# The waits at the head of the pooling band matmuls on the tensor engine (layer 1, multiscale pool)

A Trainium2 kernel in raw Bass, reviewed for correctness before it was run.

## The reference

~~~python
import jax
import jax.numpy as jnp
from jax import lax
import numpy as np
D_MODEL = 1024
BATCH = 1
SEQ = 256
DEPTH = 4
DEC_BATCH = 8
DEC_SEQ = 8
PAST_LEN = 2048
PAGE_SIZE = 128
N_MIXERS = 4
EPS = 1e-6
CHUNK = 128
D_A = D_MODEL
A_GROUPS = 8
A_GDIM = D_A // A_GROUPS
POOL_WINDOWS = (2, 4, 8, 16)
POOL_GROUPS = len(POOL_WINDOWS)
POOL_GDIM = D_MODEL // POOL_GROUPS
POOL_BUF = max(POOL_WINDOWS) - 1
D_C = D_MODEL
CONV_WIDTH = 31
CONV_BUF = CONV_WIDTH - 1
GDN_HEADS = 8
GDN_DK = 128
GDN_DV = 128
GDN_CONV = 4
GDN_BUF = GDN_CONV - 1
GDN_QKV = GDN_HEADS * (2 * GDN_DK + GDN_DV)
GDN_CHUNK = 64
D_FF = 2816
FFN_CONV = 3
FFN_BUF = FFN_CONV - 1
N_A = (DEPTH + 3) // 4
N_B = (DEPTH + 2) // 4
N_C = (DEPTH + 1) // 4
N_D = DEPTH // 4
kernel_name = 'hybrid_chunkmlp_pool_conformer_gdn_step'
F32 = jnp.float32
def rmsnorm(x, g):
    xf = x.astype(F32)
    y = xf * lax.rsqrt(jnp.mean(xf * xf, axis=-1, keepdims=True) + EPS)
    return y.astype(x.dtype) * g
def layernorm(x, g, b):
    xf = x.astype(F32)
    mu = jnp.mean(xf, axis=-1, keepdims=True)
    var = jnp.mean(jnp.square(xf - mu), axis=-1, keepdims=True)
    return ((xf - mu) * lax.rsqrt(var + EPS)).astype(x.dtype) * g + b
def l2norm(x):
    xf = x.astype(F32)
    return (xf * lax.rsqrt(jnp.sum(xf * xf, axis=-1, keepdims=True) + EPS)).astype(x.dtype)
def causal_dwconv(x, buf, w):
    k, c = w.shape
    t = x.shape[1]
    xp = jnp.concatenate([buf.astype(x.dtype), x], axis=1)
    y = lax.conv_general_dilated(xp, w[:, None, :].astype(x.dtype), window_strides=(1,),
                                 padding='VALID', dimension_numbers=('NWC', 'WIO', 'NWC'),
                                 feature_group_count=c)
    return y, xp[:, t:]
def chunk_mlp(h, start_pos, w_in, b_in, ln_g, ln_b, w_s, b_s, w_out):
    bsz, t, _ = h.shape
    u, v = jnp.split(jax.nn.gelu(h @ w_in + b_in), 2, axis=-1)
    v = layernorm(v, ln_g, ln_b)
    n_chunks = -(-t // CHUNK)
    vp = jnp.pad(v, ((0, 0), (0, n_chunks * CHUNK - t), (0, 0)))
    vp = vp.reshape(bsz, n_chunks, CHUNK, A_GROUPS, A_GDIM)
    causal = jnp.tril(jnp.ones((CHUNK, CHUNK), dtype=bool))
    ws = jnp.where(causal, w_s, 0.0)
    mixed = jnp.einsum('gij,bnjgc->bnigc', ws, vp) + b_s.T[None, None, :, :, None]
    mixed = mixed.reshape(bsz, n_chunks * CHUNK, D_A)[:, :t]
    last_start = ((start_pos + t - 1) // CHUNK) * CHUNK - start_pos
    return (u * mixed) @ w_out, v[:, last_start:]
def multiscale_pool(h, buf, start_pos, w_grp, scale):
    bsz, t, _ = h.shape
    hp = jnp.concatenate([buf.astype(h.dtype), h], axis=1)
    cs = jnp.pad(jnp.cumsum(hp.astype(F32), axis=1), ((0, 0), (1, 0), (0, 0)))
    pos = start_pos + jnp.arange(t)
    outs = []
    for gi, win in enumerate(POOL_WINDOWS):
        sl = slice(gi * POOL_GDIM, (gi + 1) * POOL_GDIM)
        hi = cs[:, POOL_BUF + 1:POOL_BUF + 1 + t, sl]
        lo = cs[:, POOL_BUF + 1 - win:POOL_BUF + 1 - win + t, sl]
        cnt = jnp.minimum(pos + 1, win).astype(F32)[None, :, None]
        outs.append((hi - lo) / cnt)
    pooled = jnp.concatenate(outs, axis=-1).astype(h.dtype) - h
    pooled = pooled.reshape(bsz, t, POOL_GROUPS, POOL_GDIM)
    y = jnp.einsum('btgc,gcd->btgd', pooled, w_grp).reshape(bsz, t, D_MODEL) * scale
    return y, hp[:, t:]
def conformer_conv(h, buf, w_pw1, b_pw1, w_dw, b_dw, ln_g, ln_b, w_pw2, b_pw2):
    a, gt = jnp.split(h @ w_pw1 + b_pw1, 2, axis=-1)
    z = a * jax.nn.sigmoid(gt)
    z, new_buf = causal_dwconv(z, buf, w_dw)
    z = jax.nn.silu(layernorm(z + b_dw, ln_g, ln_b))
    return z @ w_pw2 + b_pw2, new_buf
def chunk_gated_delta(q, k, v, g, beta, s0):
    bsz, t, nh, _ = q.shape
    dv = v.shape[-1]
    c = GDN_CHUNK if t >= GDN_CHUNK else t
    n = -(-t // c)
    pad = n * c - t
    def blocks(a):
        a = jnp.pad(a.astype(F32), ((0, 0), (0, pad)) + ((0, 0),) * (a.ndim - 2))
        a = a.reshape((bsz, n, c) + a.shape[2:])
        return jnp.moveaxis(a, (1, 3), (0, 2))
    qb, kb, vb, gb, bb = blocks(q), blocks(k), blocks(v), blocks(g), blocks(beta)
    gc = jnp.cumsum(gb, axis=-1)
    incl = jnp.tril(jnp.ones((c, c), dtype=bool))
    strict = jnp.tril(jnp.ones((c, c), dtype=bool), k=-1)
    decay = jnp.exp(jnp.where(incl, gc[..., :, None] - gc[..., None, :], -jnp.inf))
    k_beta = kb * bb[..., None]
    lmat = jnp.where(strict, jnp.einsum('nbhid,nbhjd->nbhij', k_beta, kb) * decay, 0.0)
    rhs = jnp.concatenate([vb * bb[..., None], k_beta * jnp.exp(gc)[..., None]], axis=-1)
    sol = lax.linalg.triangular_solve(lmat + jnp.eye(c, dtype=F32), rhs, left_side=True,
                                      lower=True, unit_diagonal=True)
    u, w = sol[..., :dv], sol[..., dv:]
    qk = jnp.where(incl, jnp.einsum('nbhid,nbhjd->nbhij', qb, kb) * decay, 0.0)
    def step(s, xs):
        q_c, k_c, u_c, w_c, g_c, qk_c = xs
        v_new = u_c - jnp.einsum('bhck,bhkv->bhcv', w_c, s)
        o_c = (jnp.einsum('bhck,bhkv->bhcv', q_c * jnp.exp(g_c)[..., None], s)
               + jnp.einsum('bhij,bhjv->bhiv', qk_c, v_new))
        g_last = g_c[..., -1]
        s = (s * jnp.exp(g_last)[..., None, None]
             + jnp.einsum('bhck,bhcv->bhkv', k_c * jnp.exp(g_last[..., None] - g_c)[..., None], v_new))
        return s, o_c
    s_final, o = lax.scan(step, s0.astype(F32), (qb, kb, u, w, gc, qk))
    o = jnp.moveaxis(o, (0, 2), (1, 3)).reshape(bsz, n * c, nh, dv)[:, :t]
    return o.astype(q.dtype), s_final.astype(s0.dtype)
def gated_deltanet(h, conv_buf, s0, w_qkv, w_conv, w_ab, dt_bias, a_log, w_g, o_norm_g, w_out):
    bsz, t, _ = h.shape
    qkv, new_buf = causal_dwconv(h @ w_qkv, conv_buf, w_conv)
    qkv = jax.nn.silu(qkv)
    hk = GDN_HEADS * GDN_DK
    q = l2norm(qkv[..., :hk].reshape(bsz, t, GDN_HEADS, GDN_DK)) * (GDN_DK ** -0.5)
    k = l2norm(qkv[..., hk:2 * hk].reshape(bsz, t, GDN_HEADS, GDN_DK))
    v = qkv[..., 2 * hk:].reshape(bsz, t, GDN_HEADS, GDN_DV)
    ab = (h @ w_ab).astype(F32)
    beta = jax.nn.sigmoid(ab[..., :GDN_HEADS])
    g = -jnp.exp(a_log.astype(F32)) * jax.nn.softplus(ab[..., GDN_HEADS:] + dt_bias.astype(F32))
    o, s_new = chunk_gated_delta(q, k, v, g, beta, s0)
    gate = jax.nn.silu(h @ w_g).reshape(bsz, t, GDN_HEADS, GDN_DV)
    o = rmsnorm(o, o_norm_g) * gate
    return o.reshape(bsz, t, GDN_HEADS * GDN_DV) @ w_out, new_buf, s_new
def conv_ffn(h, buf, w_up, w_dw, b_dw, w_down):
    a, b = jnp.split(h @ w_up, 2, axis=-1)
    a, new_buf = causal_dwconv(a, buf, w_dw)
    return (jax.nn.silu(a + b_dw) * b) @ w_down, new_buf
def trunk(x, start_pos, pool_buf, conv_buf, gdnc_buf, gdns, ffn_buf, p):
    chunk_v, pool_new, conv_new, gdnc_new, gdns_new, ffn_new = [], [], [], [], [], []
    for i in range(DEPTH):
        j = i // N_MIXERS
        kind = i % N_MIXERS
        h = rmsnorm(x, p['norm_mix_g'][i])
        if kind == 0:
            y, vr = chunk_mlp(h, start_pos, p['a_w_in'][j], p['a_b_in'][j], p['a_ln_g'][j],
                              p['a_ln_b'][j], p['a_w_s'][j], p['a_b_s'][j], p['a_w_out'][j])
            chunk_v.append(vr)
        elif kind == 1:
            y, nb = multiscale_pool(h, pool_buf[j], start_pos, p['b_w_grp'][j], p['b_scale'][j])
            pool_new.append(nb)
        elif kind == 2:
            y, nb = conformer_conv(h, conv_buf[j], p['c_w_pw1'][j], p['c_b_pw1'][j], p['c_w_dw'][j],
                                   p['c_b_dw'][j], p['c_ln_g'][j], p['c_ln_b'][j],
                                   p['c_w_pw2'][j], p['c_b_pw2'][j])
            conv_new.append(nb)
        else:
            y, nb, ns = gated_deltanet(h, gdnc_buf[j], gdns[j], p['d_w_qkv'][j], p['d_w_conv'][j],
                                       p['d_w_ab'][j], p['d_dt_bias'][j], p['d_a_log'][j],
                                       p['d_w_g'][j], p['d_o_norm_g'][j], p['d_w_out'][j])
            gdnc_new.append(nb)
            gdns_new.append(ns)
        x = x + y
        h = rmsnorm(x, p['norm_ffn_g'][i])
        y, fb = conv_ffn(h, ffn_buf[i], p['f_w_up'][i], p['f_w_dw'][i], p['f_b_dw'][i], p['f_w_down'][i])
        ffn_new.append(fb)
        x = x + y
    x = rmsnorm(x, p['norm_final_g'])
    return (x, jnp.stack(chunk_v), jnp.stack(pool_new), jnp.stack(conv_new), jnp.stack(gdnc_new),
            jnp.stack(gdns_new), jnp.stack(ffn_new))
def setup_inputs(seed: int = 0) -> dict:
    key = jax.random.key(seed)
    ks = list(jax.random.split(key, 48))
    def nrm(shape, scale):
        return scale * jax.random.normal(ks.pop(), shape, F32)
    def gain(shape):
        return 1.0 + nrm(shape, 0.05)
    D = D_MODEL
    H = GDN_HEADS
    dt = jnp.exp(jax.random.uniform(ks.pop(), (N_D, H), F32, np.log(1e-3), np.log(1e-1)))
    a_init = jax.random.uniform(ks.pop(), (N_D, H), F32, 1.0, 16.0)
    return {
        'x_prompt': nrm((BATCH, SEQ, D), 1.0),
        'x_sample': nrm((DEC_BATCH, DEC_SEQ, D), 1.0),
        'state_pool': nrm((N_B, DEC_BATCH, POOL_BUF, D), 1.0),
        'state_conv': nrm((N_C, DEC_BATCH, CONV_BUF, D_C), 0.5),
        'state_gdn_conv': nrm((N_D, DEC_BATCH, GDN_BUF, GDN_QKV), 1.0),
        'state_gdn_S': nrm((N_D, DEC_BATCH, H, GDN_DK, GDN_DV), 0.3),
        'state_ffn_conv': nrm((DEPTH, DEC_BATCH, FFN_BUF, D_FF), 1.0),
        'norm_mix_g': gain((DEPTH, D)),
        'norm_ffn_g': gain((DEPTH, D)),
        'norm_final_g': gain((D,)),
        'a_w_in': nrm((N_A, D, 2 * D_A), D ** -0.5),
        'a_b_in': nrm((N_A, 2 * D_A), 0.02),
        'a_ln_g': gain((N_A, D_A)),
        'a_ln_b': nrm((N_A, D_A), 0.02),
        'a_w_s': nrm((N_A, A_GROUPS, CHUNK, CHUNK), CHUNK ** -0.5),
        'a_b_s': gain((N_A, A_GROUPS, CHUNK)),
        'a_w_out': nrm((N_A, D_A, D), 0.5 * D_A ** -0.5),
        'b_w_grp': nrm((N_B, POOL_GROUPS, POOL_GDIM, POOL_GDIM), POOL_GDIM ** -0.5),
        'b_scale': 0.3 + nrm((N_B, D), 0.05),
        'c_w_pw1': nrm((N_C, D, 2 * D_C), D ** -0.5),
        'c_b_pw1': nrm((N_C, 2 * D_C), 0.02),
        'c_w_dw': nrm((N_C, CONV_WIDTH, D_C), CONV_WIDTH ** -0.5),
        'c_b_dw': nrm((N_C, D_C), 0.02),
        'c_ln_g': gain((N_C, D_C)),
        'c_ln_b': nrm((N_C, D_C), 0.02),
        'c_w_pw2': nrm((N_C, D_C, D), 0.5 * D_C ** -0.5),
        'c_b_pw2': nrm((N_C, D), 0.02),
        'd_w_qkv': nrm((N_D, D, GDN_QKV), D ** -0.5),
        'd_w_conv': nrm((N_D, GDN_CONV, GDN_QKV), 0.5),
        'd_w_ab': nrm((N_D, D, 2 * H), 0.5 * D ** -0.5),
        'd_dt_bias': dt + jnp.log(-jnp.expm1(-dt)),
        'd_a_log': jnp.log(a_init),
        'd_w_g': nrm((N_D, D, H * GDN_DV), D ** -0.5),
        'd_o_norm_g': gain((N_D, GDN_DV)),
        'd_w_out': nrm((N_D, H * GDN_DV, D), 0.5 * (H * GDN_DV) ** -0.5),
        'f_w_up': nrm((DEPTH, D, 2 * D_FF), D ** -0.5),
        'f_w_dw': nrm((DEPTH, FFN_CONV, D_FF), FFN_CONV ** -0.5),
        'f_b_dw': nrm((DEPTH, D_FF), 0.02),
        'f_w_down': nrm((DEPTH, D_FF, D), 0.5 * D_FF ** -0.5),
    }
def reference(x_prompt, x_sample, state_pool, state_conv, state_gdn_conv, state_gdn_S, state_ffn_conv,
              norm_mix_g, norm_ffn_g, norm_final_g,
              a_w_in, a_b_in, a_ln_g, a_ln_b, a_w_s, a_b_s, a_w_out,
              b_w_grp, b_scale,
              c_w_pw1, c_b_pw1, c_w_dw, c_b_dw, c_ln_g, c_ln_b, c_w_pw2, c_b_pw2,
              d_w_qkv, d_w_conv, d_w_ab, d_dt_bias, d_a_log, d_w_g, d_o_norm_g, d_w_out,
              f_w_up, f_w_dw, f_b_dw, f_w_down):
    p = dict(norm_mix_g=norm_mix_g, norm_ffn_g=norm_ffn_g, norm_final_g=norm_final_g,
             a_w_in=a_w_in, a_b_in=a_b_in, a_ln_g=a_ln_g, a_ln_b=a_ln_b, a_w_s=a_w_s, a_b_s=a_b_s,
             a_w_out=a_w_out, b_w_grp=b_w_grp, b_scale=b_scale,
             c_w_pw1=c_w_pw1, c_b_pw1=c_b_pw1, c_w_dw=c_w_dw, c_b_dw=c_b_dw, c_ln_g=c_ln_g,
             c_ln_b=c_ln_b, c_w_pw2=c_w_pw2, c_b_pw2=c_b_pw2,
             d_w_qkv=d_w_qkv, d_w_conv=d_w_conv, d_w_ab=d_w_ab, d_dt_bias=d_dt_bias, d_a_log=d_a_log,
             d_w_g=d_w_g, d_o_norm_g=d_o_norm_g, d_w_out=d_w_out,
             f_w_up=f_w_up, f_w_dw=f_w_dw, f_b_dw=f_b_dw, f_w_down=f_w_down)
    bp = x_prompt.shape[0]
    dt = x_prompt.dtype
    (y_prompt, p_chunk_v, p_pool, p_conv, p_gdn_conv, p_gdn_S, p_ffn) = trunk(
        x_prompt, 0,
        jnp.zeros((N_B, bp, POOL_BUF, D_MODEL), dt),
        jnp.zeros((N_C, bp, CONV_BUF, D_C), dt),
        jnp.zeros((N_D, bp, GDN_BUF, GDN_QKV), dt),
        jnp.zeros((N_D, bp, GDN_HEADS, GDN_DK, GDN_DV), dt),
        jnp.zeros((DEPTH, bp, FFN_BUF, D_FF), dt), p)
    (y_sample, s_chunk_v, s_pool, s_conv, s_gdn_conv, s_gdn_S, s_ffn) = trunk(
        x_sample, PAST_LEN, state_pool, state_conv, state_gdn_conv, state_gdn_S, state_ffn_conv, p)
    return (y_prompt, y_sample, p_chunk_v, s_chunk_v, p_pool, s_pool, p_conv, s_conv,
            p_gdn_conv, s_gdn_conv, p_gdn_S, s_gdn_S, p_ffn, s_ffn)
_drawn_inputs = setup_inputs
def setup_inputs(seed=0):
    import zlib
    import numpy as np
    out = dict(_drawn_inputs(seed))
    spreads = {}
    factors = {'a_ln_b': 2.744, 'c_b_dw': 4.032, 'c_ln_b': 7.648, 'd_o_norm_g': 4.71, 'f_b_dw': 4.227}
    for name, (base, spread) in spreads.items():
        noise = np.random.default_rng([zlib.crc32(name.encode()), seed]).standard_normal(out[name].shape)
        drawn = base * np.exp(spread * noise) if base else spread * noise
        out[name] = jnp.asarray(drawn.astype(out[name].dtype))
    for name, factor in factors.items():
        out[name] = (out[name] * factor).astype(out[name].dtype)
    return out
~~~

## The kernel before

This version passed the check below.

Parts that the change does not touch are left out, as marked.

~~~python
from contextlib import ExitStack
import concourse.bass as bass
from concourse import mybir
F32 = mybir.dt.float32
F32R = mybir.dt.float32r
ACT = mybir.ActivationFunctionType
ALU = mybir.AluOpType
P = 128
D = 1024
KT = D // P
SEQ, NB, DEC = 256, 8, 8
NT = SEQ + NB * DEC
DEPTH = 4
DFF = 2816
FT = DFF // P
PARTS = ((0, 6), (6, 11), (11, 17), (17, 22))
EPS = 1e-6
SLOTS = 4
ARENA = 10984
CONVW = 31
PETAPS = (12, 12, 12, 12, 12, 12, 12, 14)
POOLW = (2, 4, 8, 16)
CHUNK = 64
CHUNKS = SEQ // CHUNK
TW = 3 * P
HEADS = 8
UNIT = KT * P
def padded(h):
    return h + SEQ + NB * (h + DEC)
FW, PW, CW, QW = padded(2), padded(15), padded(30), padded(3)
# ... lines 31 to 38 left out
COL, NCOL = _columns()
PHASES = []
# ... lines 41 to 51 left out
UNITS = _u
# ... lines 53 to 83 left out
def trunk_kernel(nc, t, out, layers=DEPTH):
    ctx = ExitStack()
    with ctx:
        def sb(name, shape, dt=F32):
            return ctx.enter_context(nc.sbuf_tensor(name, shape, dt))
        def sem(name):
            return ctx.enter_context(nc.semaphore(name))
        bank = [ctx.enter_context(nc.psum_tensor(f"bank{i}", [P, 512], F32)) for i in range(8)]
# ... lines 92 to 97 left out
        X = sb("X", [P, KT * NT])
# ... lines 99 to 107 left out
        R = sb("R", [P, NT])
# ... lines 109 to 122 left out
        M = sb("M", [P, ARENA])
# ... lines 124 to 142 left out
        band_steps, band_ready, band_scaled = sem("band_steps"), sem("band_ready"), sem("band_scaled")
        x_turned, xT_ready, p_turned, pT_ready = sem("x_turned"), sem("xT_ready"), sem("p_turned"), sem("pT_ready")
        colsum_done, colstd_ready = sem("colsum_done"), sem("colstd_ready")
        r_ready, pool_state = sem("r_ready"), sem("pool_state")
# ... lines 147 to 200 left out
        BW = 2 * P + 16 + 2 * NB * DEC
# ... lines 202 to 226 left out
        SS = two(NB * P)
# ... lines 228 to 231 left out
        WQ = two(2 * NT)
        VN = two(CHUNKS * P)
# ... lines 234 to 241 left out
        VX = bx
# ... lines 243 to 251 left out
        scr_g = nc.dram_tensor("scr_g", [HEADS, 2, NT], F32).ap()
        scr_n = nc.dram_tensor("scr_n", [2 * HEADS, NT], F32).ap()
        GDN_STORED = 18 + 1 + 2 * HEADS
        ZEROS = 9 + len(zeroed)
        BETA, GC, KDEC, EG = 0, 32, 64, 96
        C_BETA, C_GC, C_KDEC, C_EG, C_BEG = (HEADS * i for i in range(5))
# ... lines 258 to 263 left out
        G_READY, RW_READY, RN_READY, ROWS_READY = 3, 4, 5, 6
        GT_READY, RW_READY_A = 5, 7
        PAIR_STEPS = 46
        block = ctx.enter_context(nc.Block())
        NORMS = 2 * layers
        phases = [p for p in PHASES if p[1] < layers]
        LAST = START[phases[-1][0], phases[-1][1]] + phases[-1][2]
# ... lines 271 to 408 left out
        def _(pool):
# ... lines 410 to 449 left out
                    pool.tensor_tensor(QT[x], QT[x], mincl[:, 0:NT], ALU.mult).then_inc(qt_ready, 1)
                for k in range(4):
                    split_lo(b * 4 + (u0 + 4 + k), k, UNIT)
                for x in range(2):
                    h = b * 2 + x
                    pool.wait_ge(sv_done, h + 1)
                    last = sampled(eg[x][:, SEQ:NT])[:, :, DEC - 1:DEC].to_broadcast([P, NB, P])
                    pool.tensor_tensor(sampled(SS[x]), sampled(SS[x]), last, ALU.mult).then_inc(sdec_ready, 1)
                for x in range(2):
                    h = b * 2 + x
                    pool.wait_ge(vns_ready, h + 1)
                    pool.tensor_tensor(sampled(VX[x]), bcast(VNs[x], NB, P),
                                       mseq.rearrange("p (b t) -> p b t", t=1).to_broadcast([P, NB, P]),
                                       ALU.mult).then_inc(vx_ready, 1)
            def pooling_bands(g):
                w, B = POOLW[g], band[g]
                x, y = B[:, BAND0:BAND1], B[:, BAND1:BANDN]
                n, o = B[0:64, BANDN:BANDO], B[0:120, BANDO:BW]
                G.mark(pool.memset(B[:, 16:BW], 1.0 / w))
                G.mark(pool.tensor_copy(B[:, 0:16], par[:, COL["inv"] + 16 * g:COL["inv"] + 16 * g + 16]))
                G.wait()
                G.mark(pool.affine_select(out=x, in_=x, compare_op=ALU.is_ge, fill=0.0, base=0,
                                          pattern=[[1, P + 16]], channel_multiplier=-1))
                G.mark(pool.affine_select(out=y, in_=y, compare_op=ALU.is_ge, fill=0.0, base=0,
                                          pattern=[[1, P]], channel_multiplier=-1))
                n3, o3 = sampled(n), sampled(o)
                G.mark(pool.affine_select(out=n3, in_=n3, compare_op=ALU.is_ge, fill=0.0, base=0,
                                          pattern=[[DEC, NB], [1, DEC]], channel_multiplier=-1))
                G.mark(pool.affine_select(out=o3, in_=o3, compare_op=ALU.is_ge, fill=0.0, base=w - 16,
                                          pattern=[[-15, NB], [-1, DEC]], channel_multiplier=1))
                G.wait()
                G.mark(pool.affine_select(out=x, in_=x, compare_op=ALU.is_ge, fill=0.0, base=w - 1,
                                          pattern=[[-1, P + 16]], channel_multiplier=1))
                G.mark(pool.affine_select(out=y, in_=y, compare_op=ALU.is_ge, fill=0.0, base=w - 1,
                                          pattern=[[-1, P]], channel_multiplier=1))
                G.mark(pool.affine_select(out=n3, in_=n3, compare_op=ALU.is_ge, fill=0.0, base=0,
                                          pattern=[[-DEC, NB], [0, DEC]], channel_multiplier=1))
                pool.affine_select(out=o3, in_=o3, compare_op=ALU.is_ge, fill=0.0, base=14,
                                   pattern=[[15, NB], [0, DEC]], channel_multiplier=-1).then_inc(band_ready, 1)
                G.wait()
                G.mark(pool.affine_select(out=n3, in_=n3, compare_op=ALU.is_ge, fill=0.0, base=w - 1,
                                          pattern=[[-DEC, NB], [-1, DEC]], channel_multiplier=1))
                pool.tensor_tensor(x[:, 0:P], x[:, 0:P], ident[:, :], ALU.subtract).then_inc(band_ready, 1)
                pool.tensor_tensor(y, y, ident[:, :], ALU.subtract).then_inc(band_ready, 1)
                G.wait()
                pool.tensor_tensor(n, n, ident[0:64, 0:64], ALU.subtract).then_inc(band_ready, 1)
            def pool_states():
                pool.wait_ge(r_ready, 1)
                pool.wait_ge(pool_in, 16)
                pool.wait_ge(g_hi, KT * 3)
                x = Gf[:, :].rearrange("p (m t) -> p m t", t=NT)
                new = pnew.rearrange("p (m t) -> p m t", t=135)
                old = pst.rearrange("p (m b t) -> p m b t", b=NB, t=15)
                pool.tensor_tensor(new[:, :, 0:15], x[:, :, SEQ - 15:SEQ], R[:, SEQ - 15:SEQ]
                                   .rearrange("p (m t) -> p m t", m=1).to_broadcast([P, KT, 15]),
                                   ALU.mult).then_inc(pool_state, 1)
                for b in range(NB):
                    ins = pool.tensor_tensor(new[:, :, 22 + 15 * b:30 + 15 * b], x[:, :, SEQ + DEC * b:SEQ + DEC * (b + 1)],
                                             R[:, SEQ + DEC * b:SEQ + DEC * (b + 1)]
                                             .rearrange("p (m t) -> p m t", m=1).to_broadcast([P, KT, DEC]), ALU.mult)
                ins.then_inc(pool_state, 1)
                for b in range(NB):
                    ins = pool.tensor_copy(new[:, :, 15 + 15 * b:22 + 15 * b], old[:, :, b, 8:15])
                ins.then_inc(pool_state, 1)
            G = Steps(pool, band_steps)
            for name, l, n, w in phases:
                u0, first = START[name, l], 0
                if name == "a_in":
                    for k in range(4):
                        split_lo(k, k, w)
                    first = 1
                    pool.wait_ge(mix_in, 48)
                    for ap, width in ((wsT, 128), (wbd, 64)):
                        v = ap.rearrange("p (g i) -> p g i", i=width)
                        pool.affine_select(out=v, in_=v, compare_op=ALU.is_ge, fill=0.0, base=0,
                                           pattern=[[0, KT], [1, width]], channel_multiplier=-1)\
                            .then_inc(consts, 1)
                if name == "d_out":
                    first = 1
                if name == "d_vg":
                    for k in range(4):
                        split_lo(u0 + k, k, UNIT)
                    gdn_pair(0)
                    with pool.Fori(1, 4) as b:
                        gdn_pair(b)
                    continue
                if name == "c_pw1":
                    pool.wait_ge(par_in, 16)
                    for m in range(KT):
                        conv_weights(m)
                    continue
                if name == "f_up" and l == 0:
                    for b in range(n // 4):
                        for k in range(4):
                            split_lo(b * 4 + u0 + k, k, w)
                        if b in (2, 4, 6, 8):
                            pooling_bands(b // 2 - 1)
                    continue
                if name == "b_grp":
                    for k in range(4):
                        if k == 2:
                            pool_states()
                        split_lo(u0 + k, k, w)
                    first = 1
                with pool.Fori(first, n // 4) as b:
                    for k in range(4):
                        split_lo(b * 4 + (u0 + k), k, w or down_cols(k))
                if name == "d_ab":
                    pool.wait_ge(stored, 16 * 18)
                    pool.wait_ge(std_ready, 7)
                    for ap in zeroed:
                        pool.memset(ap, 0.0).then_inc(consts, 1)
                if name == "f_up" and l == 1 and l + 1 < layers:
                    pool.wait_ge(stored, 32)
                    if True:
                        pool.memset(zpad.rearrange("p (m c) -> p m c", c=CW)[:, :, 0:30], 0.0).then_inc(consts, 1)
        @block.tensor
        def _(pe):
            def unit(u, k, hh, hl, dst, tiles, start=True, stop=True, ready=None):
                pe.wait_ge(hi_ready, u + 1)
                pe.wait_ge(half_ready, u + 1)
                for n, kt in enumerate(tiles):
                    if n == len(tiles) // 2:
                        pe.wait_ge(lo_ready, u + 1)
                    if ready:
                        pe.wait_ge(ready[0], ready[1] + kt + 1)
                    h, lo = tile_of(hh, kt), tile_of(hl, kt)
                    wh, wl = whi[k][:, n * P:(n + 1) * P], wlo[k][:, n * P:(n + 1) * P]
                    nc.tensor.matmul(dst, wh, h, start=start and n == 0, stop=False)
                    nc.tensor.matmul(dst, wh, lo, start=False, stop=False)
                    ins = nc.tensor.matmul(dst, wl, h, start=False, stop=stop and n == len(tiles) - 1)
                ins.then_inc(unit_done, 1)
            def in_unit(u, k, ready=None):
                if not isinstance(u, int) or u > 2:
                    pe.wait_ge(evac, u - 2)
                unit(u, k, Gh, Gl, acc[k][:, 0:NT], range(KT), ready=ready)
            def norm_stat(e):
                pe.wait_ge(ssq_ready, KT * (e + 1))
                if e == 0:
                    pe.wait_ge(consts, 1)
                nc.tensor.matmul(stat[:, 0:NT], ones[:, :], ssq[:, :], start=True, stop=True).then_inc(stat_done, 1)
            def ln_stat_sum(n):
                pe.wait_ge(ln_sum, n)
                nc.tensor.matmul(stat[:, 0:NT], ones[:, :], ssq[:, :], start=True, stop=True).then_inc(ln_stat, 1)
            def first_body(name, l, e):
                u0 = START[name, l]
                in_unit(u0, 0, (g_ready, gains(e)))
                norm_stat(e)
                for k in range(1, 4):
                    in_unit(u0 + k, k)
            def more_bodies(name, l, first, end):
                u0 = START[name, l]
                with pe.Fori(first, end) as b:
                    for k in range(4):
                        in_unit(b * 4 + (u0 + k), k)
            def out_phase(name, l, tiles_of):
                u0, h0 = START[name, l], htile(l, False)
                for m in range(KT):
                    pe.wait_ge(evac, u0 + m - 2)
                    unit(u0 + m, m % 4, Hh, Hl, acc[m % 4][:, 0:NT], tiles_of(m), ready=(h_ready, h0))
            def down_phase(l):
                u0, h0 = START["f_down", l], htile(l, True)
                def out_tile(u, i, free, ready=None):
                    pe.wait_ge(evac, free)
                    for q, (a, z) in enumerate(PARTS):
                        unit(u + q, q, Hh, Hl, acc[i][:, 0:NT], range(a, z), q == 0, q == 3, ready)
                out_tile(u0, 0, u0 - 3, (h_ready, h0))
                out_tile(u0 + 4, 1, u0)
                if l == 0:
                    for m in range(2, KT):
                        out_tile(u0 + 4 * m, m % 2, u0 + 4 * (m - 1))
                        if m == KT - 2:
                            turn_pool_state()
                        turn_x(m - 2)
                    return
                with pe.Fori(1, 4) as b:
                    for i in range(2):
                        u = b * 8 + (u0 + 4 * i)
                        out_tile(u, i, u - 4)
            def turn_x(m):
                pe.wait_ge(g_hi, 2 * KT + m + 1)
                if m >= 2:
                    pe.wait_ge(xT_ready, m - 1)
                x, dst = tile_of(Gf, m), mixb[m % 2]
                nc.tensor.transpose(dst[:, 0:128], x[:, 0:128], ident[:, :])
                nc.tensor.transpose(dst[:, 128:256], x[:, 128:256], ident[:, :])
                nc.tensor.transpose(dst[0:64, 256:384], x[:, 256:320], ident[:, :]).then_inc(x_turned, 1)
            def turn_pool_state():
                pe.wait_ge(pool_in, 16)
                for m in range(KT):
                    ins = nc.tensor.transpose(acc[2 + m // 4][0:120, m % 4 * P:(m % 4 + 1) * P], tile_of(pst, m, 120), ident[:, :])
                ins.then_inc(p_turned, 1)
            def column_sums():
                pe.wait_ge(ssq_ready, KT * 3)
                nc.tensor.matmul(mixb[2][:, 0:1], ssq[:, 0:128], ones[:, 0:1], start=True, stop=True)
                nc.tensor.matmul(mixb[2][:, 1:2], ssq[:, 128:256], ones[:, 0:1], start=True, stop=True)
                nc.tensor.matmul(mixb[2][0:64, 2:3], ssq[:, 256:320], ones[:, 0:1], start=True, stop=True).then_inc(colsum_done, 1)
            def pool_tile(m):
                g, dst = m // 2, mixb[m % 2]
                B, C, px = bandr[g], band[g], pstT[:, m * P:(m + 1) * P]
                pe.wait_ge(xT_ready, KT)
                pe.wait_ge(pT_ready, 2)
                pe.wait_ge(band_scaled, 3 * (g + 1))
                if m >= 2:
                    pe.wait_ge(h_ready, htile(1, False) + m - 1)
                nc.tensor.matmul(dst[:, 128:256], xT[m][:, 128:256], B[:, BAND1:BANDN], start=True, stop=False)
                nc.tensor.matmul(dst[:, 128:144], xT[m][:, 0:128], B[:, 128:144], start=False, stop=True)
                nc.tensor.matmul(dst[:, 0:128], xT[m][:, 0:128], B[:, 0:128], start=True, stop=True)
                nc.tensor.matmul(dst[:, 256:320], px, C[0:120, BANDO:BW], start=True, stop=False)
                nc.tensor.matmul(dst[:, 256:320], xT[m][0:64, 256:384], B[0:64, BANDN:BANDO], start=False, stop=True)\
                    .then_inc(h_mid, 1)
            def ffn(l):
                first_body("f_up", l, 2 * l + 1)
                more_bodies("f_up", l, 1, 11)
                down_phase(l)
            first_body("a_in", 0, 0)
            for k in range(4):
                in_unit(4 + k, k)
            in_unit(8, 0)
            in_unit(9, 1)
            ln_stat_sum(1)
            for k in range(2, 6):
                in_unit(8 + k, k % 4)
            ln_stat_sum(2)
            for k in range(6, 8):
                in_unit(8 + k, k % 4)
            pe.wait_ge(consts, 8)
            def v_transposes(g):
                pe.wait_ge(v_ready, g + 1)
                if g >= 2:
                    pe.wait_ge(vtok_ready, g - 1)
                v, dst = tile_of(V3, g), mixb[g % 2]
                nc.tensor.transpose(dst[:, 0:128], v[:, 0:128], ident[:, :])
                nc.tensor.transpose(dst[:, 128:256], v[:, 128:256], ident[:, :])
                nc.tensor.transpose(dst[0:64, 256:384], v[:, 256:320], ident[:, :]).then_inc(vT_done, 1)
            def position_mix(g):
                pe.wait_ge(vtok_ready, g + 1)
                if g >= 1:
                    pe.wait_ge(mix_read, g)
                vt, w, dst = vtok[g % 2], wsT[:, g * 128:(g + 1) * 128], mixb[2]
                nc.tensor.matmul(dst[:, 0:128], vt[:, 0:128], w, start=True, stop=True)
                nc.tensor.matmul(dst[:, 128:256], vt[:, 128:256], w, start=True, stop=True)
                nc.tensor.matmul(dst[:, 256:320], vt[0:64, 256:384], wbd[:, g * 64:(g + 1) * 64],
                                 start=True, stop=True).then_inc(mixed, 1)
            v_transposes(0)
            for g in range(KT):
                if g + 1 < KT:
                    v_transposes(g + 1)
                position_mix(g)
            out_phase("a_out", 0, lambda m: range(KT))
            ffn(0)
            if layers > 1:
                turn_x(KT - 2)
                column_sums()
                turn_x(KT - 1)
                norm_stat(2)
                u0 = START["b_grp", 1]
                pool_tile(0)
                pool_tile(1)
                for m in range(KT):
                    if m + 2 < KT:
                        pool_tile(m + 2)
                    pe.wait_ge(evac, u0 + m - 2)
                    unit(u0 + m, m % 4, Hh, Hl, acc[m % 4][:, 0:NT], (m // 2 * 2, m // 2 * 2 + 1),
                         ready=(h_ready, htile(1, False)))
                ffn(1)
            if layers > 2:
                u0 = START["c_pw1", 2]
                def glu_units(m):
                    for v in range(2):
                        u = u0 + 2 * m + v
                        if m == 0:
                            pe.wait_ge(evac, u0 - 4 * (1 - v))
                        else:
                            pe.wait_ge(evac, u - 1)
                            pe.wait_ge(z_ready, m)
                        unit(u, u % 4, Gh, Gl, acc[v][:, 0:NT], range(KT), ready=(g_ready, gains(4)) if m + v == 0 else None)
                        if m + v == 0:
                            norm_stat(4)
                def conv_taps_of(m):
                    pe.wait_ge(rep_ready, m + 1)
                    pe.wait_ge(diag_ready, m + 1)
                    if m >= 2:
                        pe.wait_ge(conv_read, m - 1)
                    i = m % 2
                    for n in range(PETAPS[m]):
                        ins = nc.tensor.matmul(mixb[i][:, 0:NT], diag[i][:, n * P:(n + 1) * P],
                                               windows(i, CONVW - PETAPS[m] + n), start=n == 0, stop=n == PETAPS[m] - 1)
                    ins.then_inc(conv_done, 1)
                def conv_mean(m):
                    pe.wait_ge(conv_read, m + 1)
                    ins = nc.tensor.matmul(acc[2][:, 0:NT], ones[:, :], tile_of(Z3, m), start=m == 0, stop=m == KT - 1)
                    if m == KT - 1:
                        ins.then_inc(mean_done, 1)
                glu_units(0)
                for m in range(KT):
                    if m < KT - 1:
                        glu_units(m + 1)
                        if m >= 1:
                            conv_mean(m - 1)
                    conv_taps_of(m)
                conv_mean(KT - 2)
                conv_mean(KT - 1)
                for m in range(KT):
                    pe.wait_ge(csq_ready, m + 1)
                    ins = nc.tensor.matmul(acc[3][:, 0:NT], ones[:, :], sq[m % 2][:, 0:NT], start=m == 0, stop=m == KT - 1)
                    ins.then_inc(csq_read, 1)
                out_phase("c_pw2", 2, lambda m: range(KT))
                ffn(2)
            if layers > 3:
                u0 = START["d_ab", 3]
                pe.wait_ge(evac, u0 - 4)
                for q in range(4):
                    unit(u0 + q, q, Gh, Gl, acc[3][:, 0:NT], range(2 * q, 2 * q + 2), q == 0, q == 3, (g_ready, gains(6)))
                norm_stat(6)
                def l2_sum(n, i):
                    pe.wait_ge(l2sq_ready, n + 1)
                    for c in range(3):
                        at = n + 16 * c
                        dst = mixb[0][:, at:at + 1] if isinstance(at, int) else mixb[0][:, bass.ds(at, 1)]
                        ins = nc.tensor.matmul(dst, sq[i][:, c * P:(c + 1) * P], ones[:, 0:1], start=True, stop=True)
                    ins.then_inc(l2sums, 1)
                def turn(dst, src, n=3, w=P):
                    for c in range(n):
                        ins = nc.tensor.transpose(dst[0:w, c * P:(c + 1) * P], src[:, c * w:(c + 1) * w], ident[:, :])
                    return ins
                u0 = START["d_qk", 3]
                for k in range(4):
                    pe.wait_ge(evac, u0 - 4 if k < 3 else u0)
                    unit(u0 + k, k, Gh, Gl, acc[k][:, 0:NT], range(KT))
                    if k == 1:
                        pe.wait_ge(consts, ZEROS)
                        pe.wait_ge(ab_v, G_READY)
                        turn(mixb[1], G1).then_inc(ab_t, 1)
                    if k == 3:
                        l2_sum(0, 0)
                pe.wait_ge(ab_a, GT_READY)
                for c in range(3):
                    ins = nc.tensor.matmul(mixb[2][:, c * P:(c + 1) * P], gT[:, c * P:(c + 1) * P],
                                           mincl[:, c * P:(c + 1) * P], start=True, stop=True)
                ins.then_inc(ab_t, 1)
                with pe.Fori(1, 4) as b:
                    for k in range(4):
                        in_unit(b * 4 + (u0 + k), k)
                        l2_sum(b * 4 + (k - 3), (k + 1) % 2)
                l2_sum(13, 1)
                l2_sum(14, 0)
                l2_sum(15, 1)
                pe.wait_ge(ab_v, RW_READY)
                pe.wait_ge(ab_a, RW_READY_A)
                turn(mixb[1], RW).then_inc(ab_t, 1)
                pe.wait_ge(ab_v, RN_READY)
                turn(mixb[2], rnc, w=16).then_inc(ab_t, 1)
                def gdn_pair(b):
                    u0 = START["d_vg", 3]
                    if not isinstance(b, int):
                        pe.wait_ge(ss_ready, b * 2 - 1)
                        pe.wait_ge(osd_ready, b * 2 - 1)
                    for k in range(4):
                        in_unit(b * 4 + (u0 + k), k)
                    T3 = range(3)
                    def T(ap, c, w=P):
                        return ap[:, c * P:c * P + w]
                    for x in range(2):
                        h, (ba, bb, bc, bd) = b * 2 + x, bank[4 * x:4 * x + 4]
                        if x == 0:
                            pe.wait_ge(evac, b * 4 + (u0 + 4))
                            if isinstance(b, int):
                                pe.wait_ge(ab_v, ROWS_READY)
                                pe.wait_ge(std_ready, 7)
                        pe.wait_ge(kb_ready, h + 1)
                        for c in T3:
                            nc.tensor.matmul(T(ba, c, (P, P, 64)[c]), T(kh[x], c), T(kb[x], c, (P, P, 64)[c]),
                                             start=True, stop=True)
                        for c in T3:
                            ins = nc.tensor.matmul(T(bb, c, (P, P, 64)[c]), T(kh[x], c), T(qh[x], c, (P, P, 64)[c]),
                                                   start=True, stop=True)
                        ins.then_inc(kk_done, 1)
                        turn(bc, kh[x])
                        pe.wait_ge(silu_ready, h + 1)
                        turn(bd, vf[x]).then_inc(kv_turned, 1)
                    for x in range(2):
                        pe.wait_ge(tt_ready, b * 2 + (x + 1))
                        turn(bank[4 * x], TT[x]).then_inc(t_turned, 1)
                    for lev in range(5):
                        n = 3 if lev < 2 else 2
                        for x in range(2):
                            ba = bank[4 * x]
                            if lev == 0:
                                pe.wait_ge(t_ready, b * 2 + (x + 1))
                            else:
                                pe.wait_ge(inv_ready, b * 10 + (2 * (lev - 1) + x + 1))
                            for c in range(n):
                                ins = nc.tensor.matmul(T(ba, c), T(LT[x], c), T(Tm[x], c), start=True, stop=True)
                            ins.then_inc(lt_done, 1)
                        for x in range(2):
                            bb, bc = bank[4 * x + 1:4 * x + 3]
                            pe.wait_ge(b_ready, b * 10 + (2 * lev + x + 1))
                            if lev == 0:
                                pe.wait_ge(kv_scaled, b * 2 + (x + 1))
                            for c in range(n):
# ... lines 851 to 924 left out
        def _(act):
# ... lines 926 to 1000 left out
            def x_columns(m):
                act.wait_ge(x_turned, m + 1)
                nc.scalar.activation(xT[m][:, 0:256], mixb[m % 2][:, 0:256], ACT.Copy)
                nc.scalar.activation(xT[m][0:64, 256:384], mixb[m % 2][0:64, 256:384], ACT.Copy).then_inc(xT_ready, 1)
            def ffn(l):
                act.wait_ge(fst_in, 16 * (l + 1))
# ... lines 1007 to 1218 left out
        def _(dve):
            S = Steps(dve, dve_steps)
# ... lines 1221 to 1291 left out
            def ffn(l):
                factor(std_ready, 2 * l + 2)
                up_body(l, 0, True)
                S_PER = 2 * 4
# ... lines 1296 to 1377 left out
            if layers > 1:
# ... lines 1379 to 1383 left out
                for g in range(4):
                    B, C = band[g], bandr[g]
# ... lines 1386 to 1486 left out
            if layers > 3:
# ... lines 1488 to 1584 left out
                def gdn_pair(b):
# ... lines 1586 to 1595 left out
                    for x in range(2):
# ... lines 1597 to 1606 left out
                        for c in range(3):
                            a, z = c * P, min((c + 1) * P, NT)
                            k_ = h + (c * 5 * HEADS + C_GC)
                            sc = cols[:, k_:k_ + 1] if isinstance(h, int) else cols[:, bass.ds(k_, 1)]
                            ins = vec.tensor_scalar(dec[x][:, a:z], gcb[x][:, a:z], sc, 0.0, ALU.subtract, ALU.min)
                            if c < 2:
                                S.mark(ins)
# ... lines 1614 to 1796 left out
OUTS = {"y": (P, KT * NT), "chunk_v": (P, KT, 192), "pool": (P, KT * 135), "conv_p": (KT, P, 30),
# ... lines 1798 to 1818 left out
def kernel(**inputs):
# ... lines 1820 to 1825 left out
    args = {n: nc.dram_tensor("in_" + n, a.shape, _mybir.dt.from_np(a.dtype), kind="ExternalInput").ap()
            for n, a in t.items()}
    outs = {n: nc.dram_tensor("out_" + n, shape, _mybir.dt.float32, kind="ExternalOutput").ap()
# ... lines 1829 to 1833 left out
~~~

## The change

The pooling stage multiplies transposed token columns by banded matrices, and each tile lands in one of two alternating PSUM banks. Every tile used to wait until all eight transposed columns had been copied out. The new wait asks only for what each tile needs, so tile 0 can start after seven copies while the eighth is still being evacuated from the other bank. Tiles 1 to 7 keep the full count.

~~~diff
--- before.py
+++ after.py
@@ -646,9 +646,9 @@
                 nc.tensor.matmul(mixb[2][0:64, 2:3], ssq[:, 256:320], ones[:, 0:1], start=True, stop=True).then_inc(colsum_done, 1)
             def pool_tile(m):
                 g, dst = m // 2, mixb[m % 2]
                 B, C, px = bandr[g], band[g], pstT[:, m * P:(m + 1) * P]
-                pe.wait_ge(xT_ready, KT)
+                pe.wait_ge(xT_ready, min(KT, KT - 1 + m))
                 pe.wait_ge(pT_ready, 2)
                 pe.wait_ge(band_scaled, 3 * (g + 1))
                 if m >= 2:
                     pe.wait_ge(h_ready, htile(1, False) + m - 1)
~~~

## The check

The check is the build for the chip, then a run in the instruction-level simulator with its race detector on. The run must end, and the outputs must be finite and agree with the reference within bounds. The ways it can end:

A. it passes
B. a data race: two accesses to the same memory (SBUF, PSUM or DRAM) that nothing orders, a PSUM bank conflict among them
C. a semaphore race: a wait that different increments can meet, or an increment or clear that is not ordered with a wait and can change what the wait sees
D. deadlock or hang: instructions wait on each other for ever, whether the build finds the cycle, the simulator stops, or the run times out
E. NaN or inf turns up in an output or on the way
F. wrong values: finite, but they differ from the reference by more than the check allows
G. a read of memory that was never written or still holds another tile's data, or an access out of bounds
H. the build refuses the kernel: no space, an operand or instruction that the hardware rules do not allow, or a check of the builder such as low-precision accumulation
I. the chip stops the program with an error

## The review, before the run

The only difference is the threshold in `pe.wait_ge(xT_ready, min(KT, KT - 1 + m))`. With KT = 8 it gives 7 for m = 0 and 8 for m = 1 to 7. Only `pool_tile(0)` is relaxed, by one count. `m` is a Python int at every call, so `min` folds at build time.

**PSUM bank reuse (highest risk).** `pool_tile(0)` writes `mixb[0]`. The transposes alternate through `mixb[m % 2]`, so `mixb[0]` was last filled by `turn_x(6)` and last read by `x_columns(6)`. That function puts its `.then_inc(xT_ready, 1)` on its second copy, which takes the count to 7. Threshold 7 is therefore exactly the release of `mixb[0]`.

The copy that may still run is `x_columns(7)`, which reads `mixb[1]`. The `bank{i}` tensors are `[P, 512]` fp32, one full bank each, so the PE write and ACT read touch different banks. The Trainium skill's PSUM page makes an overlap a collision only within one bank and quadrant. `pool_tile(1)` writes `mixb[1]` and still waits for 8.

**The unsignalled first copy.** `x_columns` makes two copies and signals only on the second. The new wait relies on ACT finishing them in order. `turn_x` already relied on this: `pe.wait_ge(xT_ready, m - 1)` at m = 6 waits for 5, the second copy of `x_columns(4)`, before rewriting `mixb[0]`. That version passed.

**Operands of tile 0.** It reads `xT[0]` only, covered by count 1. The three slices `[:, 0:128]`, `[:, 128:256]` and `[0:64, 256:384]` are the ranges `x_columns` writes. `px` is guarded by `pT_ready >= 2`, and `bandr[0]` by `band_scaled >= 3`; both waits are unchanged. The raw `band[0]` slice relies on the same band ordering as before.

**Ordering previously gained for free.** The old wait also ordered PE after whatever ACT ran between copies 6 and 7. Before `pool_tile(1)` restores that ordering, PE issues only tile 0's five matmuls and its `h_mid` increment. Their inputs have their own waits.

`x_columns(7)` reads `mixb[1]` and writes `xT[7]`. The consumer of `h_mid` reads `mixb[0]` and produces H tile 0. `xT[7]` must survive until `pool_tile(7)`, long after H tile 0 is written, so the two could not share storage even before. The first `b_grp` `unit` follows `pool_tile(1)` in PE order and still comes after count 8.

The consumer's body and ACT's code between the two copies are not shown. This transitive ordering deserves the least trust.

**Semaphore counts.** The shown increment of `xT_ready` is one per tile on ACT, eight in total, each behind its own wait for `x_turned >= m + 1`. Counts 1 to 6 already serve as intermediate thresholds in `turn_x`, so 7 is no new kind of wait. No clear or second producer appears.

**Deadlock.** A lower threshold cannot add a wait cycle. `turn_x(7)` still precedes `pool_tile(0)` in PE order, so ACT can always reach count 8. If ACT needed `h_mid` before copy 7, the old code would have hung.

**Later tiles.** Tiles 2 to 7 keep the `h_ready` wait for reuse of `mixb`. `column_sums` uses `mixb[2]` and `norm_stat` uses `stat`, neither touched by tile 0.

**Numerics and build rules.** Matmuls, operands, start/stop flags, shapes and dtypes are unchanged, so results and written-bits are the same. No read reaches unwritten memory.

Chances: A 0.94, B 0.03, C 0.01, D 0.005, E 0.002, F 0.006, G 0.003, H 0.003, I 0.001.

Forecast: A.

## The result

The version passed the check. It also gave the right result on a Trainium2 chip.

## An earlier try

An earlier version of this change failed with a data race:

~~~text
PsumBankConflict: PSUM bank conflict (core 0): PE WRITE(bank6) and the earlier Activation READ(bank6) both use PSUM bank 6, partitions 0-31, and nothing orders them: the earlier instruction is Activation instruction #302 and engine PE is only synchronized with Activation instructions through #300. Two engines may not access one 2048-byte PSUM bank within the same 32-partition quadrant at the same time, reads included and whether or not their bytes overlap (here partitions 0-63 on Activation and 0-127 on PE): the bank is one single-ported RAM per partition and the hardware does not arbitrate. On trn2 the NEFF runs to completion and NRT reports TRAINIUM_NC_ERROR_TYPE_PSUM_COLLISION (NRT_EXEC_COMPLETED_WITH_ERR, code 1004), a colliding read can return corrupted data and a colliding Activation or DVE write is mostly dropped; measured for every pairing of a PE write, an Activation read or write and a DVE read or write in one block, clean across quadrants and across banks. Order the two with a semaphore wait, or put them on different banks. (neuron-cc's scheduler fences such pairs, in a pass concourse does not run; Tile serializes the accesses to each PSUM bank.)
[cut]
~~~

From that version to this one:

~~~diff
--- before.py
+++ after.py
@@ -641,19 +641,19 @@
                 ins.then_inc(p_turned, 1)
             def column_sums():
                 pe.wait_ge(ssq_ready, KT * 3)
                 nc.tensor.matmul(mixb[2][:, 0:1], ssq[:, 0:128], ones[:, 0:1], start=True, stop=True)
                 nc.tensor.matmul(mixb[2][:, 1:2], ssq[:, 128:256], ones[:, 0:1], start=True, stop=True)
                 nc.tensor.matmul(mixb[2][0:64, 2:3], ssq[:, 256:320], ones[:, 0:1], start=True, stop=True).then_inc(colsum_done, 1)
             def pool_tile(m):
                 g, dst = m // 2, mixb[m % 2]
                 B, C, px = bandr[g], band[g], pstT[:, m * P:(m + 1) * P]
-                pe.wait_ge(xT_ready, m + 1)
+                pe.wait_ge(xT_ready, min(KT, KT - 1 + m))
                 pe.wait_ge(pT_ready, 2)
                 pe.wait_ge(band_scaled, 3 * (g + 1))
                 if m >= 2:
                     pe.wait_ge(h_ready, htile(1, False) + m - 1)
                 nc.tensor.matmul(dst[:, 128:256], xT[m][:, 128:256], B[:, BAND1:BANDN], start=True, stop=False)
                 nc.tensor.matmul(dst[:, 128:144], xT[m][:, 0:128], B[:, 128:144], start=False, stop=True)
                 nc.tensor.matmul(dst[:, 0:128], xT[m][:, 0:128], B[:, 0:128], start=True, stop=True)
                 nc.tensor.matmul(dst[:, 256:320], px, C[0:120, BANDO:BW], start=True, stop=False)
                 nc.tensor.matmul(dst[:, 256:320], xT[m][0:64, 256:384], B[0:64, BANDN:BANDO], start=False, stop=True)\
~~~

## Why

For tiles 0 and 1 the `xT_ready` wait at the head of `pool_tile` does two jobs. It makes the operand `xT[m]` ready, and it releases the PSUM bank `mixb[m % 2]` from the scalar engine's last read of it. The second job sets the number.

**Bank reuse for tile 0.** The PE order in layer 1 is `turn_x(KT - 2)`, `column_sums()`, `turn_x(KT - 1)`, `norm_stat(2)`, `pool_tile(0)`, `pool_tile(1)`. `turn_x(6)` is the last transpose into `mixb[0]`, and `x_columns(6)` is its last reader. That function signals on its second copy, `...ACT.Copy).then_inc(xT_ready, 1)`, and brings the count to 7. `min(KT, KT - 1 + m)` is 7 for m = 0, exactly that count. The scalar engine may then still be in `x_columns(7)`, but that reads `mixb[1]`, a different bank.

**Bank reuse for tile 1.** `mixb[1]` is last read by `x_columns(7)`, whose signal is count 8. The formula gives 8 for m = 1.

**The earlier try decides the point.** It used `pe.wait_ge(xT_ready, m + 1)`, so m = 0 waited for 1. By then `turn_x(7)` had already waited for `m - 1` = 6, so the new wait added nothing. By `xT_ready`, PE was synchronized only through `x_columns(5)`.

The report fits tile 1. PE is ordered with Activation "through #300", and the conflicting read is #302 on partitions 0-63. #302 is the second copy of `x_columns(7)`, `mixb[m % 2][0:64, 256:384]`, which has just those partitions. The PE side covers 0-127, as every matmul of `pool_tile` does. The binding of `mixb` to bank numbers is among the lines left out; bank 6 is `mixb[1]`.

In that try the operand was never the problem: `m + 1` is the right count for `xT[m]`. Only the bank `mixb[1]` was unprotected. Tile 1 waited for 2 where it needs 8. The report shown is of this conflict.

**Tiles 2 to 7.** Their bank was last written by `pool_tile(m - 2)` and read by that tile's consumer. The unchanged `pe.wait_ge(h_ready, htile(1, False) + m - 1)` covers this. `xT[7]`, the last operand, is covered by count 8.

**Two copies, one signal.** Each `x_columns` increments only on its second copy, so count 7 must imply that the first copy of `x_columns(6)` has finished reading too. `turn_x` relies on this too, and the race detector accepted it here.

**Small slips.** A threshold of 6 for m = 0 would repeat the effective ordering of the earlier try for tile 0. Dropping `min` would make m = 2 wait for 9, while the shown increments of `xT_ready` total eight, so PE would stall there unless a line left out adds more. Neither was run in that form.

**Not settled.** The body of the consumer of `h_mid` is left out, so the evidence for it is mainly that the runs passed. No timing is shown, so whether the earlier start saves any time is unknown.

## On a chip

A simulator pass leaves open whether, on silicon, the second copy's increment really comes after the first copy has finished its PSUM read. The PSUM page of the Trainium skill says the scalar engine's queue is strict FIFO and that PSUM does not arbitrate colliding accesses. For this version the Trainium2 run gave the right result, which agrees with the ordering but does not prove it for every timing.

## The review in hindsight

The review was right. The step that decided it was tracing the last scalar-engine reader of each bank instead of only the operand: "Threshold 7 is therefore exactly the release of `mixb[0]`." The earlier try bears this out, because its wait for 2 at tile 1 left PE at the 6 already obtained in `turn_x(7)`, and the detector reported a PSUM bank conflict.

The review also checked tile 1 separately against `mixb[1]` and noted that the first copy carries no signal. It named the ordering through the unseen consumer of `h_mid` and the unseen ACT code between the two copies as the least trusted place, and the run passed there.

## What to carry to other kernels

When a wait is lowered, list everything the old value ordered: among it the operands that become ready, the last reader of the destination bank that is about to be overwritten, and whatever else the signalling engine ran before the old count. With alternating banks, work out the count for each bank from its last reader, and compare it with what earlier waits on the same engine already guarantee. A threshold that matches only the operand can add no ordering at all, as the earlier `m + 1` did for tile 0.
